# A change to a kernel

A Trainium2 kernel in Tile. Each change is traced through the code before it is run; then its result is given, and at the end why.

## The inputs

From the reference program:

~~~python
D_MODEL = 2048
BATCH = 1
SEQ = 512
DEPTH = 1
N_META = 16
CHUNK = 128
PAD = CHUNK - N_META
A_HEADS = 8
A_DK = 64
A_DV = 2 * A_DK
Q_W = A_HEADS * 2 * A_DK
V_W = A_HEADS * A_DV
D_SSM = D_MODEL
S_HEADDIM = 64
S_HEADS = D_SSM // S_HEADDIM
S_GROUPS = 4
S_HPG = S_HEADS // S_GROUPS
S_STATE = 128
S_CONV = 4
CONV_DIM = D_SSM + 2 * S_GROUPS * S_STATE
SPLIT_SIZES = [Q_W, Q_W, V_W, V_W, D_SSM, CONV_DIM, S_HEADS, D_MODEL, D_MODEL]
P_IN = sum(SPLIT_SIZES)
SPLIT_IDX = [int(v) for v in np.cumsum(SPLIT_SIZES)[:-1]]
EPS = 1e-6
NEG = -1e30
kernel_name = 'hybrid_diffattn_ssd_gated_merge'
_first_inputs = setup_inputs
_narrow_inputs = setup_inputs
~~~

The reference program's inputs, by name, type and shape:

~~~text
x: float32 [1, 512, 2048]
meta: float32 [16, 2048]
norm_g: float32 [1, 2048]
w_in: float32 [1, 2048, 13344]
conv_w: float32 [1, 4, 3072]
conv_b: float32 [1, 3072]
dt_bias: float32 [1, 32]
a_log: float32 [1, 32]
d_skip: float32 [1, 32]
ssm_norm_g: float32 [1, 2048]
lam_q1: float32 [1, 64]
lam_k1: float32 [1, 64]
lam_q2: float32 [1, 64]
lam_k2: float32 [1, 64]
subln_g: float32 [1, 128]
w_br_attn: float32 [1, 1024, 2048]
w_br_ssm: float32 [1, 2048, 2048]
w_out: float32 [1, 2048, 2048]
final_g: float32 [2048]
~~~

## The kernel

This version passes the check below. Parts that the changes do not touch are left out, as marked.

~~~python
from contextlib import ExitStack
import numpy as np
import concourse.bass as bass
import concourse.tile as tile
from concourse import mybir
from concourse._compat import with_exitstack
from concourse.masks import make_identity
F32 = mybir.dt.float32
F32R = mybir.dt.float32r
AF = mybir.ActivationFunctionType
ALU = mybir.AluOpType
PSUM = bass.MemoryType.PSUM
DRAM = bass.MemoryType.DRAM
P = 128
D = 2048
S = 512
M = 16
L = S + M
HL = L // 2
KT = D // P
NT = S // P
OUT = (KT, P, S)
EPS = 1e-6
NH = 8
NG = 4
HPG = 8
LAM_INIT = 0.2
FAR = 1e33
MA_FIRST = 4
C_Q, C_K, C_V, C_G, C_Z, C_X = 0, 1024, 2048, 3072, 4096, 6144
C_B, C_C, C_DT, C_MA, C_MS = 8192, 8704, 9216, 9248, 11296
ORDER = ("P1", "P6", "P7", "P4", "P2", "P3", "P5")
ORDER_FIRST = ("P1", "P2")
ORDER_REST = ("P6", "P7", "P4", "P3", "P5")
K_IN = (list(range(8)), list(range(8, 16)))
K_ATT = ([0, 2, 4, 6], [1, 3, 5, 7])
K_OUT = (list(range(0, KT, 2)), list(range(1, KT, 2)))
K_SSM = ([4 * g + j for g in range(NG) for j in range(2)], [4 * g + 2 + j for g in range(NG) for j in range(2)])
def plan():
    def gate(name, i):
        return (name, i, "S", "in", [({"ma": C_MA, "ms": C_MS, "z": C_Z}[name] + 256 * i, 256)])
    jobs = [("kva", 0, "A", "in", [(C_K, P), (C_V, P)]),
            ("ma", 0, "F", "in", [(C_MA, 256)]), ("dt", 0, "F", "dt", [(0, 32)]),
            ("ma", 1, "F", "in", [(C_MA + 256, 256)])]
    for h in range(NH):
        jobs.append(("kv", h, "S", "in", [(C_K + P * h, P), (C_V + P * h, P)]))
        jobs.append(("qg", h, "S", "in", [(C_Q + P * h, P), (C_G + P * h, P)]))
    jobs += [gate("ma", i) for i in range(2, MA_FIRST)]
    for g in range(NG):
        jobs.append(("bc", g, "S", "in", [(C_B + P * g, P), (C_C + P * g, P)]))
    for j in range(8):
        jobs.append(("xs", j, "S", "in", [(C_X + 256 * j, 256)]))
    rest = [("ma", i) for i in range(MA_FIRST, 8)] + [("ms", i) for i in range(8)]
    for g in range(NG):
        jobs += [gate("z", 2 * g), gate("z", 2 * g + 1)]
        for _ in range((2, 2, 2, 6)[g]):
            jobs.append(gate(*rest.pop(0)))
    for i in range(8):
        jobs.append(("ya", i, "F", "att", [(256 * i, 256)]))
    for i in range(8):
        jobs.append(("ys", i, "S", "ssm", [(256 * i, 256)]))
    for i in range(8):
        jobs.append(("out", i, "F" if i == 0 else "S", "out", [(256 * i, 256)]))
    return jobs
def halves(mat):
    return {"in": K_IN, "att": K_ATT, "ssm": K_SSM, "out": K_OUT}[mat]
def pack_weights(mats):
    out = []
    for _, _, form, mat, cols in plan():
# ... lines 70 to 79 left out
        else:
            if mat == "dt":
                w = np.concatenate([w, np.zeros_like(w)])
            kt = 1024 // w.shape[2]
            out.append(w.reshape(-1, kt, P, w.shape[2]).transpose(0, 2, 1, 3).reshape(-1, P, 1024))
    return np.ascontiguousarray(np.concatenate(out, axis=0))
@with_exitstack
def block_kernel(ctx, tc, t_in, out):
    nc = tc.nc
    act, dve, pool, pe, sp = nc.scalar, nc.vector, nc.gpsimd, nc.tensor, nc.sync
    wd = t_in["w_all"]
    jobs = plan()
    const = ctx.enter_context(tc.tile_pool(name="const", bufs=1))
    wp = ctx.enter_context(tc.tile_pool(name="wp", bufs=1))
    xb = ctx.enter_context(tc.tile_pool(name="xb", bufs=1))
    dram = ctx.enter_context(tc.tile_pool(name="dram", bufs=1, space=DRAM))
    pss = ctx.enter_context(tc.tile_pool(name="pss", bufs=1, space=PSUM))
    def side_ps():
        return pss.tile([P, 512], F32, tag="s", bufs=4, name="s_ps")
    def dense_ps():
        return psd.tile([P, 512], F32, tag="d", bufs=ps_bufs, name="d_ps")
    d_ths = dram.tile([KT, P, S], F32, name="d_ths")
    d_tha = dram.tile([KT, P, S], F32, name="d_tha")
    d_t1 = dram.tile([KT, P, S], F32, name="d_t1")
    d_yg = dram.tile([2, 2, P, 8, 256], F32, name="d_yg")
    d_oa = dram.tile([2, 2, P, 4, 256], F32, name="d_oa")
    d_acs = dram.tile([32, S], F32, name="d_acs")
    d_dt = dram.tile([32, L], F32, name="d_dt")
    d_x = dram.tile([24, P, L], F32, name="d_x")
    d_sz = dram.tile([KT, P, S], F32, name="d_sz")
    tiles_of = []
    n_tiles = 0
    for _, _, form, mat, _ in jobs:
        n = 2 if form == "A" else {"att": 2, "dt": 1}.get(mat, 4)
        tiles_of.append(list(range(n_tiles, n_tiles + n)))
        n_tiles += n
    WB = 5
    wt = {}
    wstate = {"next": 0, "done": 0}
    def pump(most=1 << 30):
        while wstate["next"] < min(wstate["done"] + WB, n_tiles, most):
            i = wstate["next"]
            w = wp.tile([P, 1024], F32, tag="w", bufs=WB, name="w")
            sp.dma_start(w, wd[i])
            wt[i] = w
            wstate["next"] += 1
    def release(n=1):
        wstate["done"] += n
        pump()
    def split(src, n=512):
        h = wp.tile([P, 512], F32R, tag="wh", bufs=5, name="wh")
        l = wp.tile([P, 512], F32R, tag="wl", bufs=5, name="wl")
        act.activation(h[:, :n], src, AF.Copy)
        dve.tensor_tensor(l[:, :n], src, h[:, :n].bitcast(F32), ALU.subtract)
        return h, l
    def padd(dst, a, b):
        pool.tensor_tensor(dst, a, b, ALU.add)
    def psub(dst, a, b):
        pool.tensor_tensor(dst, a, b, ALU.subtract)
    def vsub(dst, a, b):
        dve.tensor_tensor(dst, a, b, ALU.subtract)
    def vadd(dst, a, b):
        dve.tensor_tensor(dst, a, b, ALU.add)
    def pmul(dst, a, b):
        pool.tensor_tensor(dst, a, b, ALU.mult)
    tasks, active = [], []
    pace = {"space": 3, "since": 1 << 30, "max": 3, "steps": 1}
    def run_side():
        pace["since"] += 1
        if tasks and len(active) < pace["max"] and pace["since"] >= pace["space"]:
            active.append(tasks.pop(0))
            pace["since"] = 0
        for g in list(active):
            if next(g, 0) is not None:
                active.remove(g)
    def drain():
        while tasks or active:
            run_side()
    xv = {}
    TOK = {"P1": "B11", "P5": "T1", "P6": "T2", "P7": "T3", "P4": "T4", "P2": "B21", "P3": "B22"}
    parity = [0]
    def strassen(ji, width, lo, dst, fin, end=None, first=None):
        mat = jobs[ji][3]
        kp = 4 if mat == "att" else 8
        nu = kp // 4
        st = {}
        def block(b, u):
            at = {"A11": 0, "A21": 1, "A22": 2, "A12": 3}[b] * nu + u
            return wt[tiles_of[ji][at // 2]][:, (at % 2) * 512:(at % 2 + 1) * 512]
        def ahead(b, u):
            return wt[tiles_of[first][("A11", "A12").index(b)]][:, u * 512:(u + 1) * 512]
        def sums(p, u):
            us = slice(u * 512, (u + 1) * 512)
            pump()
            if p == "P6":
                if u == 0:
                    parity[0] ^= 1
                    for i in range(2):
                        st[("S1", "S2")[i]] = wp.tile([P, 1024], F32, tag=("S", "So")[i ^ parity[0]], bufs=1, name="S")
                vadd(st["S1"][:, us], block("A21", u), block("A22", u))
                vsub(st["S2"][:, us], st["S1"][:, us], block("A11", u))
            elif p == "P7":
                vsub(block("A21", u), block("A11", u), block("A21", u))
            elif p == "P3":
                vsub(block("A12", u), block("A12", u), st["S2"][:, us])
        def prep(p, u, block=block):
            pump()
            if p in ("P5", "P6"):
                return split(st["S1" if p == "P5" else "S2"][:, u * 512:(u + 1) * 512])
            r = split(block({"P1": "A11", "P7": "A21", "P4": "A22", "P2": "A12", "P3": "A12"}[p], u))
            if u == nu - 1:
                release(({"P1": 1, "P2": 1} if block == ahead else {"P7": 2, "P4": 1, "P3": 1}).get(p, 0))
            return r
        def ctile(tag):
            st[tag] = wp.tile([P, HL], F32, tag={"u4": "c1"}.get(tag, tag), bufs=1, name=tag)
            return st[tag][:, :width]
        def place(f, n, a, b=None):
            d = dst(f, n)
            for e, i, j in (d if isinstance(d, list) else [(d, width - d.shape[-1], width)]):
                if b is None:
                    act.activation(e, a[:, i:j], AF.Copy)
                else:
                    vadd(e, a[:, i:j], b[:, i:j])
            return d
        def quadrant(f, n, a, b=None):
            d = place(f, n, a, b)
            later(lambda: fin(f, n, d), 0 if end else 1)
        def post(p, ps):
            a = ps[:, :width]
            if p == "P1":
                act.activation(ctile("c1"), a, AF.Copy)
            elif p == "P6":
                vadd(ctile("u2"), a, st["c1"][:, :width])
                if first is not None:
                    quadrant(0, 0, st["u3"])
            elif p == "P7":
                vadd(ctile("u3"), a, st["u2"][:, :width])
            elif p == "P4":
                quadrant(1, 0, a, st["u3"])
            elif p == "P2":
                if first is not None:
                    vadd(ctile("u3"), a, st["c1"][:, :width])
                else:
                    quadrant(0, 0, a, st["c1"])
            elif p == "P3":
                vadd(ctile("u4"), a, st["u2"][:, :width])
                if end:
                    end(0, 1, st["u4"][:, :width])
                    end(1, 1, st["u3"][:, :width])
            else:
                ds = [place(f, 1, a, st[b]) for f, b in ((1, "u3"), (0, "u4"))]
                for f, d in zip((1, 0), ds):
                    later(lambda f=f, d=d: fin(f, 1, d), 0 if end else 1)
        def mm(p, u, h, l):
            if u == 0:
                st["ps"] = dense_ps()
            ps = st["ps"]
            xh, xl = xv[TOK[p]]
            for k in range(4):
                kk = 4 * u + k
                ks = slice(k * P, (k + 1) * P)
                for i, (a, x) in enumerate(((h, xh), (h, xl), (l, xh))):
                    pe.matmul(ps[:, :width], lhsT=a[:, ks], rhs=x[:, kk, lo:lo + width],
                              start=(kk == 0 and i == 0), stop=(kk == kp - 1 and i == 2))
            if u == nu - 1:
                later(lambda: post(p, ps))
        def unit(p, u, part):
            src = ahead if part is ORDER_FIRST else block
            return (lambda: sums(p, u)), (lambda: prep(p, u, src)), (lambda hl: mm(p, u, *hl))
        for part in (ORDER,) if first is None else (ORDER_FIRST, ORDER_REST):
            for p in part:
                for u in range(nu):
                    yield unit(p, u, part)
    def plain(ji, evac, lo=0, width=256, banks=None):
        mat = jobs[ji][3]
        nc_ = len(tiles_of[ji])
        st = {}
        def prep(c, u):
            pump()
            r = split(wt[tiles_of[ji][c]][:, u * 512:(u + 1) * 512])
            if u == 1:
                release(1)
            return r
        def tok(kk):
            if mat in ("att", "out"):
                return ("B11", "B12") if kk % 2 == 0 else ("B21", "B22"), kk // 2
            return ("B11", "B12") if kk < 8 else ("B21", "B22"), kk % 8
        def mm(c, u, h, l):
            first, last = c == 0 and u == 0, c == nc_ - 1 and u == 1
            if first:
                st["b"] = banks() if banks else [dense_ps() for _ in range(4)]
            for f in range(2):
                for n in range(2):
                    b = st["b"][2 * f + n]
                    for k in range(2):
                        q, ki = tok(4 * c + 2 * u + k)
                        xh, xl = xv[q[n]]
                        cs = slice(k * 2 * P + f * P, k * 2 * P + (f + 1) * P)
                        for i, (a, x) in enumerate(((h, xh), (h, xl), (l, xh))):
                            pe.matmul(b[:, :width], lhsT=a[:, cs], rhs=x[:, ki, lo:lo + width],
                                      start=(first and k == 0 and i == 0), stop=(last and k == 1 and i == 2))
                    if last:
                        evac(f, n, b[:, :width])
        for c in range(nc_):
            for u in range(2):
                yield None, (lambda c=c, u=u: prep(c, u)), (lambda hl, c=c, u=u: mm(c, u, *hl))
    SUMS, LOOK = 2, 3
    summed, waiting, posts = [], [], []
    def later(fn, units=1):
        if units == 0:
            fn()
        else:
            posts.append([units, fn])
    def run_posts():
        due, rest = [], []
        for e in posts:
            e[0] -= 1
            (rest if e[0] >= 0 else due).append(e)
        posts[:] = rest
        for _, fn in due:
            fn()
    def run_unit():
        hl, mm, beside, after = waiting.pop(0)
        mm(hl)
        run_posts()
        if after is not None:
            later(after, 6)
        if beside:
            for _ in range(pace["steps"]):
                run_side()
    def prepare():
        prep, *rest = summed.pop(0)
        waiting.append((prep(), *rest))
        if len(waiting) > LOOK:
            run_unit()
    def dense(units, beside=True, after=None, before=None):
        units = list(units)
        for i, (sums, prep, mm) in enumerate(units):
            if len(summed) >= SUMS:
                prepare()
            if before and i in before:
                before[i]()
            if sums:
                sums()
            summed.append((prep, mm, beside, after if i == len(units) - 1 else None))
    def flush_units():
        while summed:
            prepare()
        while waiting:
            run_unit()
    def flush():
        flush_units()
        while posts:
            run_posts()
    job_at = {(j[0], j[1]): ji for ji, j in enumerate(jobs)}
    def cload(name, shape, pl=None):
        t = (pl or const).tile(shape, F32, name=f"c_{name}")
        sp.dma_start(t, t_in[name])
        return t
    def xslot(pl, tag, shape):
        n = shape[0] * shape[1]
        t = pl.tile([P, 8 * (256 if pl is yp else HL)], F32R, tag=tag, bufs={"x": 8, "y": 6}[tag], name=tag)
        return t[:, :n].rearrange("p (k n) -> p k n", k=shape[0])
    def xsplit(dst, src, ks, eng=dve):
        h, l = dst
        act.activation(h[:, ks], src, AF.Copy)
        eng.tensor_tensor(l[:, ks], src, h[:, ks].bitcast(F32), ALU.subtract)
    gn = cload("norm_g", [P, KT])
    actx = ExitStack()
    yp = None
    ps_bufs = 3
    psd = actx.enter_context(tc.tile_pool(name="psd", bufs=1, space=PSUM))
    pso = actx.enter_context(tc.tile_pool(name="pso", bufs=1, space=PSUM))
    xt = actx.enter_context(tc.tile_pool(name="xt", bufs=1))
    gq = actx.enter_context(tc.tile_pool(name="gq", bufs=2))
    stx = ExitStack()
    st0 = stx.enter_context(tc.tile_pool(name="st0", bufs=1))
    xw = [xslot(xb, "x", (1, D))[:, 0].bitcast(F32) for _ in range(2)]
    xw += [xslot(xt, "y", (1, D))[:, 0].bitcast(F32) for _ in range(2)]
    rb = xslot(xt, "y", (2, HL)).bitcast(F32)
    for v in ("B11", "B22", "B21"):
        xv[v] = tuple(xslot(xb, "x", (8, HL)) for _ in range(2))
    xv["B12"] = tuple(xslot(xt, "y", (8, HL)) for _ in range(2))
    mw = wp.tile([P, 1024], F32, tag="S", bufs=1, name="S")
    quad = {v: st0.tile([P, 8, HL], F32, tag="q" + v, name=f"q_{v}") for v in ("B11", "B12", "B21", "B22")}
    QI = {"B11": 0, "B12": 1, "B22": 2, "B21": 3}
    q11, q12, q22, q21 = (quad[v] for v in ("B11", "B12", "B22", "B21"))
    HK = (slice(0, 4), slice(4, 8))
    def quad_load(v):
        for ks in HK:
            sp.dma_start(quad[v][:, ks], t_in["xT"][QI[v], :, ks])
    def token_load(t):
        sp.dma_start(xw[t], t_in["x"][t * P:(t + 1) * P])
# ... lines 373 to 375 left out
    token_load(1)
    quad_load("B11")
    pump(1)
    quad_load("B21")
    pump(2)
    token_load(2)
    token_load(3)
    quad_load("B12")
    pump(4)
    quad_load("B22")
    lv = st0.tile([P, 4, 64], F32, name="lv")
    sp.dma_start(lv, t_in["lam"])
    gat = cload("subln_g", [P, 1])
    ident = const.tile([P, P], F32, name="ident")
    make_identity(nc, ident)
    ones = const.tile([P, 1], F32, name="ones")
    pool.memset(ones, 1.0)
    mhalf = const.tile([P, 8], F32, name="mhalf")
    pool.memset(mhalf, -0.5)
    r5 = const.tile([P, NT + 1], F32, name="r5")
    ss = const.tile([P, NT + 1, 2], F32, name="ss")
    s5 = const.tile([P, NT + 1], F32, name="s5")
    nlam = const.tile([P, 1], F32, name="nlam")
    ls = const.tile([P, 2], F32, name="ls")
    dve.memset(ss, 0.0)
    MC = 2
    def squares(x, at, col, i):
        act.activation(x, x, AF.Square, accum_out=ss[at, col, i:i + 1])
    def token_scale(n):
# ... lines 405 to 418 left out
        for j in range(2):
            c = 2 * n + j + n
            pe.matmul(ps[:, j * P:(j + 1) * P], lhsT=r5[:, c:c + 1].to_broadcast([P, P]), rhs=ident,
                      start=True, stop=True)
        act.activation(rb[:, n, 8:], ps[:, :2 * P], AF.Copy)
        if n == 0:
            ps = side_ps()
            pe.matmul(ps[:, :M], lhsT=r5[:M, MC:MC + 1].to_broadcast([M, P]), rhs=ident[:M, :M],
                      start=True, stop=True)
            act.activation(rb[:, :, :8], ps[:, :M].rearrange("p (n t) -> p n t", n=2), AF.Copy)
    def raw(v, ks):
        g0, n = 8 * (int(v[1]) - 1), int(v[2]) - 1
        for k in range(ks.start, ks.stop):
            q = quad[v][:, k]
            dve.scalar_tensor_tensor(q, q, gn[:, g0 + k:g0 + k + 1], rb[:, n], ALU.mult, ALU.mult)
        xsplit(xv[v], quad[v][:, ks], ks)
    def x_t(v, d, p, m):
        for ks in HK:
            vsub(d[:, ks], p[:, ks], m[:, ks])
            xsplit(xv[v], d[:, ks], ks)
    def late(v, d, p, m):
        xv[v] = tuple(xslot(*((xb, "x") if v == "T1" else (xt, "y")), (8, HL)) for _ in range(2))
        x_t(v, d, p, m)
    def lam():
        for i in range(2):
            dve.tensor_tensor(lv[:, i, :], lv[:, 2 * i, :], lv[:, 2 * i + 1, :], ALU.mult)
        dve.tensor_reduce(ls, lv[:, 0:2, :], mybir.AxisListType.X, ALU.add)
        act.activation(ls, ls, AF.Exp)
        dve.scalar_tensor_tensor(nlam, ls[:, 1:2], -LAM_INIT, ls[:, 0:1], ALU.add, ALU.subtract)
        dve.tensor_scalar(gat, gat, 0.5 * (1.0 - LAM_INIT), None, ALU.mult)
    def natural(t, n):
        return [(t[:, 8 * n:8 * n + 8], 0, 8), (t[:, M + 256 * n:M + 256 * (n + 1)], 8, HL)]
    def gate_job(name, idx, spill):
        th = {}
        def dst(f, n):
            if f not in th:
                th[f] = gq.tile([P, S], F32, tag="gth", bufs=2, name="gth")
            return th[f][:, 256 * n:256 * (n + 1)]
        def fin(f, n, d):
            def squash():
                act.activation(d, d, AF.Tanh, scale=0.5)
                act.activation(d, d, AF.Copy, scale=0.5, bias=0.5)
                if n == 1:
                    sp.dma_start(spill[2 * idx + f], th[f])
            later(squash, 1)
        return strassen(job_at[name, idx], 256, 8, dst, fin)
    def plain_gate(idx):
        th = {}
        def evac(f, n, b):
            if n == 0:
                th[f] = gq.tile([P, S], F32, tag="gth", bufs=2, name="gth")
            d = th[f][:, 256 * n:256 * (n + 1)]
            if f == 0:
                act.activation(d, b, AF.Tanh, scale=0.5)
            else:
                dve.tensor_copy(d, b)
            def squash():
                if f == 1:
                    act.activation(d, d, AF.Tanh, scale=0.5)
                act.activation(d, d, AF.Copy, scale=0.5, bias=0.5)
                if n == 1:
                    sp.dma_start(d_tha[2 * idx + f], th[f])
            later(squash, 2)
        return list(plain(job_at["ma", idx], evac, 8, 256, lambda: [dense_ps() for _ in range(3)] + [side_ps()]))
    sel = const.tile([P, 32], F32, name="sel")
    padd(sel, ident[:, 0:32], ident[:, 32:64])
    for j in (2, 3):
        padd(sel, sel, ident[:, 32 * j:32 * j + 32])
    dtc = st0.tile([P, L], F32, tag="xh", name="xh")
    def dt_mm(w):
        for n in range(2):
            ps = side_ps()
            for k in range(KT):
                x = quad[(("B11", "B12") if k < 8 else ("B21", "B22"))[n]]
                j = k % 4
                pe.matmul(ps[32 * j:32 * j + 32, :HL], lhsT=w[:, 32 * k:32 * k + 32], rhs=x[:, k % 8],
# ... lines 495 to 497 left out
        def summed():
            for n in range(2):
                ns = slice(HL * n, HL * (n + 1))
                ps = side_ps()
                pe.matmul(ps[:32, :HL], lhsT=sel, rhs=dtc[:, ns], start=True, stop=True)
                act.activation(dtc[:32, ns], ps[:32, :HL], AF.Copy)
                sp.dma_start(d_dt[:, 8 * n:8 * n + 8], dtc[:32, HL * n:HL * n + 8])
                sp.dma_start(d_dt[:, M + 256 * n:M + 256 * (n + 1)], dtc[:32, HL * n + 8:HL * (n + 1)])
        later(summed, 2)
    def kv_job(hd, tiles, first=None):
        def dst(f, n):
            return natural(tiles["vT" if f else "kT"], n)
        return strassen(job_at["kv", hd], HL, 0, dst, lambda f, n, d: None, first=first)
    def dt_tile():
        pump()
        return wt[tiles_of[job_at["dt", 0]][0]]
    kv0 = {}
    kv0_units = list(kv_job(0, kv0, job_at["kva", 0]))
    ma0, ma1 = plain_gate(0), plain_gate(1)
    def begin():
        token_scale(0)
        raw("B11", HK[0])
    def second():
        token_scale(1)
        raw("B12", HK[0])
    dense(kv0_units[:4] + ma0[:5] + [(None, dt_tile, dt_mm)] + ma0[5:] + ma1 + kv0_units[4:8], before={
        0: begin, 1: lambda: raw("B11", HK[1]), 2: lambda: raw("B21", HK[0]), 3: lambda: raw("B21", HK[1]),
        5: second, 7: lambda: raw("B12", HK[1]), 9: lambda: raw("B22", HK[0]), 11: lambda: raw("B22", HK[1]),
        15: lambda: late("T1", q11, q12, q11), 17: lambda: late("T2", q11, q22, q11),
        20: lam, 22: lambda: late("T3", q12, q22, q12)})
    late("T4", q11, q21, q11)
    stx.close()
    atx = ExitStack()
    ab = atx.enter_context(tc.tile_pool(name="att", bufs=2))
    tb = ab.tile([P, 912], F32, tag="tb", bufs=1, name="tb")
    def qg_job(hd, qT, sg):
        def dst(f, n):
            return (sg if f else qT)[:, 256 * n:256 * (n + 1)]
        def fin(f, n, d):
            if f == 1:
                th = ab.tile([P, 256], F32, tag="gt", bufs=2, name="gt")
                act.activation(th, d, AF.Tanh, scale=0.5)
                later(lambda: dve.scalar_tensor_tensor(d, th, 1.0, d, ALU.add, ALU.mult))
        return strassen(job_at["qg", hd], 256, 8, dst, fin)
    def qk_parts(hd, qT, kT, qs, ks, kl):
        lo_, hi_ = slice(0, 64), slice(64, 128)
        scale = -0.125 * 2.0 ** (hd + 1)
        act.activation(qs[lo_, 0], qT[lo_], AF.Copy, scale=scale)
        act.activation(qs[hi_, 1], qT[hi_], AF.Copy, scale=scale)
        yield
        dve.scalar_tensor_tensor(qs[hi_, 0], qT[lo_], scale, qs[lo_, 0].bitcast(F32), ALU.mult, ALU.subtract)
        dve.scalar_tensor_tensor(qs[lo_, 1], qT[hi_], scale, qs[hi_, 1].bitcast(F32), ALU.mult, ALU.subtract)
        act.activation(ks[lo_, 0], kT[lo_], AF.Copy)
        act.activation(ks[hi_, 1], kT[hi_], AF.Copy)
        yield
        dve.tensor_tensor(kl[lo_], kT[lo_], ks[lo_, 0].bitcast(F32), ALU.subtract)
        dve.tensor_tensor(kl[hi_], kT[hi_], ks[hi_, 1].bitcast(F32), ALU.subtract)
        act.activation(ks[hi_, 0], kT[lo_], AF.Copy)
        act.activation(ks[lo_, 1], kT[hi_], AF.Copy)
        yield
    def attn_rows(hd, i, qs, ks, kl, vt, hs):
        slope = 2.0 ** -(hd + 1)
        n = M + (i + 1) * P
        n0 = min(n, 512)
        to = P * (3 - i)
        if i == 0:
            hs["sm"] = ab.tile([P, 2, NT], F32, tag="sm", bufs=2, name="sm")
            hs["o"] = pso.tile([P, NT, P], F32, tag="o", bufs=1, name="o_ps")
        sm, o_ps = hs["sm"], hs["o"]
        mn = ab.tile([P, 4], F32, tag="mn", bufs=3, name="mn")
        pr, pq = [], {}
        def scores(*maps):
            rows = slice(i * P, (i + 1) * P)
            todo = []
            for m in maps:
                pq[m] = [side_ps(), side_ps() if n > n0 else None]
                todo += [(m, ps, a, b) for ps, a, b in ((pq[m][0], 0, max(n0, 256)), (pq[m][1], n0, n))
                         if ps is not None]
            for m, ps, a, b in todo:
                pe.matmul(ps[:, :b - a], lhsT=qs[:, m, rows], rhs=ks[:, m, a:b], start=True, stop=False)
            for m, ps, a, b in todo:
                ms = slice(64 * m, 64 * m + 64)
                pe.matmul(ps[:, :b - a], lhsT=qs[ms, m, rows], rhs=kl[ms, a:b], start=False, stop=True)
        def biased(m):
            s_ = ab.tile([P, L], F32, tag="sc", bufs=SC, name="sc")
            dve.tensor_tensor_reduce(out=s_[:, :n0], in0=pq[m][0][:, :n0], in1=tb[:, to:to + n0], scale=1.0,
                                     scalar=FAR, op0=ALU.add, op1=ALU.min, accum_out=mn[:, m:m + 1])
            if n > n0:
                dve.tensor_tensor_reduce(out=s_[:, n0:n], in0=pq[m][1][:, :n - n0], in1=tb[:, to + n0:to + n], scale=1.0,
                                         scalar=FAR, op0=ALU.add, op1=ALU.min, accum_out=mn[:, 2 + m:3 + m])
            pr.append(s_)
# ... lines 589 to 607 left out
        cc = ab.tile([P, 1], F32, tag="cc", bufs=2, name="cc")
# ... lines 609 to 613 left out
        at = ab.tile([P, 4, P], F32, tag="at", bufs=1, name="at")
        ax = ab.tile([M, P], F32, tag="ax", bufs=1, name="ax")
# ... lines 616 to 628 left out
    def attn_out(hd, sg, hs):
        for _ in range(4):
            yield
        sm, o_ps = hs["sm"], hs["o"]
        ssq = ab.tile([P, NT], F32, tag="ssq", bufs=2, name="ssq")
        r0 = ab.tile([P, NT], F32, tag="r0", bufs=2, name="r0")
        og = ab.tile([P, NT, P], F32, tag="at", bufs=1, name="og")
# ... lines 636 to 654 left out
    def v_tokens(vT, vt):
        ps = side_ps()
        for j in range(4):
            pe.transpose(ps[:, j * P:(j + 1) * P], vT[:, j * P:(j + 1) * P], ident)
        px = side_ps()
        pe.transpose(px[:M, :P], vT[:, 4 * P:], ident)
        yield
        act.activation(vt[:, 0:4, :], ps, AF.Copy)
        act.activation(vt[:M, 4, :], px[:M, :P], AF.Copy)
        yield
    SC = 2
    def head_tasks(hd, qT, kT, vT, vt, sg):
        hs = {}
        qs = ab.tile([P, 2, S], F32R, tag="qs", bufs=1, name="qs")
        ks = ab.tile([P, 2, L], F32R, tag="ks", bufs=1, name="ks")
        kl = ab.tile([P, L], F32R, tag="kl", bufs=1, name="kl")
        tasks.append(v_tokens(vT, vt))
        tasks.append(qk_parts(hd, qT, kT, qs, ks, kl))
        for i in range(NT):
            tasks.append(attn_rows(hd, i, qs, ks, kl, vt, hs))
        tasks.append(attn_out(hd, sg, hs))
    for hd in range(NH):
        qT = ab.tile([P, S], F32, tag="qT", bufs=1, name="qT")
        kT = ab.tile([P, L], F32, tag="kT", bufs=1, name="kT")
        vT = ab.tile([P, L], F32, tag="vT", bufs=1, name="vT")
        vt = ab.tile([P, 5, P], F32, tag="vt", bufs=1, name="vt")
        sg = (ab.tile([P, S], F32, tag="sg", bufs=1, name="sg") if hd % 2 else
              gq.tile([P, S], F32, tag="gth", bufs=2, name="sg"))
# ... lines 683 to 691 left out
        dense(qg_job(hd, qT, sg), after=lambda a=(hd, qT, kT, vT, vt, sg): head_tasks(*a))
# ... lines 693 to 697 left out
    with tc.tile_pool(name="conv", bufs=2) as sb:
# ... lines 699 to 702 left out
        def conv(raw, ft):
            v = sb.tile([P, L], F32, tag="cv", bufs=3, name="cv")
            th = sb.tile([P, L], F32, tag="cth", bufs=2, name="cth")
            def taps():
                for j in (2, 1, 0):
                    dve.scalar_tensor_tensor(v, raw[:, j:j + L], cw[:, ft, j:j + 1], v, ALU.mult, ALU.add)
            def gated():
                dve.scalar_tensor_tensor(v, th, 1.0, v, ALU.add, ALU.mult)
                sp.dma_start(d_x[ft], v)
# ... lines 712 to 715 left out
        def conv_job(ji, fts):
            raws = {}
            def dst(f, n):
                if f not in raws:
                    raws[f] = sb.tile([P, L + 3], F32, tag="raw", bufs=4, name="raw")
                    pool.memset(raws[f][:, 0:3], 0.0)
                return natural(raws[f][:, 3:], n)
            def fin(f, n, d):
                if n == 1:
                    later(lambda: conv(raws[f], fts[f]), f)
            return strassen(ji, HL, 0, dst, fin)
# ... lines 727 to 732 left out
    ssc = sctx.enter_context(tc.tile_pool(name="ssc", bufs=1))
    sb = sctx.enter_context(tc.tile_pool(name="ssd", bufs=2))
    tri = ssc.tile([P, P], F32, name="tri")
# ... lines 736 to 743 left out
    dtx = sb.tile([P, 8 * P], F32, tag="mm", bufs=2, name="mm")[:32, :L]
    sp.dma_start(dtx, d_dt)
    dtk = ssc.tile([P, 5, 32], F32, name="dtk")
    acs = ssc.tile([P, 5, 32], F32, name="acs")
    eac = ssc.tile([P, 5, 32], F32, name="eac")
    dec = ssc.tile([P, 5, 32], F32, name="dec")
    dds = ssc.tile([P, 5, 32], F32, name="dds")
# ... lines 751 to 760 left out
    act.activation(e5, e5, AF.Exp, scale=-1.0)
# ... lines 762 to 789 left out
    acT = sb.tile([P, 8 * P], F32, tag="mm", bufs=2, name="mm")[:32, :S]
    act.activation(acT, ps[:32, :], AF.Copy)
    sp.dma_start(d_acs, acT)
    def z_job(idx):
        th, sz = {}, {}
        def dst(f, n):
            if f not in sz:
                sz[f] = gq.tile([P, S], F32, tag="gth", bufs=2, name="gth")
            return sz[f][:, 256 * n:256 * (n + 1)]
        def fin(f, n, d):
            t = sb.tile([P, 256], F32, tag="zt", bufs=1, name="zt")
            def gated():
                dve.scalar_tensor_tensor(d, t, 1.0, d, ALU.add, ALU.mult)
                if n == 1:
                    sp.dma_start(d_sz[2 * idx + f], sz[f])
            act.activation(t, d, AF.Tanh, scale=0.5)
            later(gated)
        return strassen(job_at["z", idx], 256, 8, dst, fin)
    def ssd_group(g):
        hs = slice(g * HPG, (g + 1) * HPG)
        fs_ = slice(4 * g, 4 * g + 4)
        def bc(ap2):
            return ap2.unsqueeze(2).to_broadcast([ap2.shape[0], HPG, 64])
        def v3(ap2):
            return ap2.rearrange("p (h d) -> p h d", h=HPG)
        def load(c):
# ... lines 816 to 818 left out
            r["x"] = sb.tile([P, 4, P], F32, tag="lx", bufs=2, name="lx")
            r["bc"] = sb.tile([P, 2, P], F32, tag="lb", bufs=2, name="lb")
# ... lines 821 to 823 left out
            if c > 0:
                r["mm"] = sb.tile([P, HPG, P], F32, tag="mm", bufs=2, name="mm")
                sp.dma_start(r["mm"], d_acs[hs, (c - 1) * P:c * P].unsqueeze(0).to_broadcast([P, HPG, P]))
                r["ea"] = sb.tile([P, 4, P], F32, tag="ea", bufs=1, name="ea")
# ... lines 828 to 832 left out
        def chunk(c):
# ... lines 834 to 851 left out
            if c < NT:
                btok = sb.tile([P, P], F32, tag="btok", bufs=1, name="btok")
                act.activation(btok[:n], pb[:n, 0:P], AF.Copy)
            if c > 0:
                cbm = sb.tile([P, P], F32, tag="cbm", bufs=1, name="cbm")
                dve.tensor_tensor(cbm, pb[:, P:2 * P], tri, ALU.mult)
                xdt = sb.tile([P, 512], F32, tag="xdt", bufs=1, name="xdt")
                dve.tensor_tensor(v3(xdt), v3(ps), bc(dtk[:, c, hs]), ALU.mult)
            if c < NT:
                xdd = sb.tile([P, 512], F32, tag="xdd", bufs=1, name="xdd")
# ... lines 862 to 873 left out
            if c > 0:
                gz = sb.tile([P, 4, P], F32, tag="lz", bufs=2, name="lz")
# ... lines 876 to 881 left out
            if c < NT:
                st_ps = side_ps()
                pe.matmul(st_ps, lhsT=btok[:n], rhs=xdd[:n], start=True, stop=True)
                s_new = sb.tile([P, 512], F32, tag="state", bufs=2, name="state")
# ... lines 886 to 889 left out
            if c > 0:
                y = sb.tile([P, 512], F32, tag="y", bufs=1, name="y")
# ... lines 892 to 914 left out
            pq = pso.tile([P, P], F32, tag="o", bufs=1, name="n_ps")
            pe.matmul(pq[:, 0:1], lhsT=y[:, :P], rhs=ones, start=True, stop=True)
            yield
            sq = sb.tile([P, 1], F32, tag="sq", bufs=2, name="sq")
# ... lines 919 to 921 left out
            pr = pso.tile([P, P], F32, tag="o", bufs=1, name="n_ps")
# ... lines 923 to 933 left out
    oq = {}
    def att_quarter(v):
        s_ = xslot(xb, "x", (8, 256))
        xatt[v] = (s_[:, 0:4], s_[:, 4:8])
        for o in (slice(0, 2), slice(2, 4)):
            xsplit(xatt[v], oq[v][:, o], o)
    xatt = {}
    pace["space"] = 10
    order = [j[:2] for j in jobs]
    rest = order[order.index(("z", 0)):order.index(("ya", 0))]
    for name, i in rest[:-1]:
        if name == "z":
            dense(z_job(i), after=(lambda g=i // 2: ssd_group(g)) if i % 2 else None)
        else:
            dense(gate_job(name, i, d_tha if name == "ma" else d_ths))
    drain()
    sctx.close()
    yst = actx.enter_context(tc.tile_pool(name="yst", bufs=1))
    for v, (kh, t) in (("B11", (0, 0)), ("B12", (0, 1)), ("B21", (1, 0)), ("B22", (1, 1))):
        oq[v] = yst.tile([P, 4, 256], F32, name=f"oq{v}")
        sp.dma_start(oq[v], d_oa[kh, t])
    name, i = rest[-1]
    dense(gate_job(name, i, d_ths), before={8 + j: (lambda v=v: att_quarter(v))
                                            for j, v in enumerate(("B11", "B12", "B21", "B22"))})
    flush()
    xv.update(xatt)
    actx.close()
    ps_bufs = 4
    psd = ctx.enter_context(tc.tile_pool(name="psd2", bufs=1, space=PSUM))
    yp = ctx.enter_context(tc.tile_pool(name="yp", bufs=1))
    gp = ctx.enter_context(tc.tile_pool(name="gp", bufs=2))
    def mtile(name):
        return yp.tile([P, 8, 256], F32, tag="m", bufs=4, name=name)
    def ya_job(idx):
        t = {}
        def evac(f, n, b):
            if n == 0:
                t[f] = gp.tile([P, S], F32, tag=("cth", "cv")[idx % 2], bufs=2, name="cth")
                sp.dma_start(t[f], d_tha[2 * idx + f])
            d = t[f][:, 256 * n:256 * (n + 1)]
            dve.tensor_tensor(d, b, d, ALU.mult)
            if n == 1:
                sp.dma_start(d_t1[2 * idx + f], t[f])
        return plain(job_at["ya", idx], evac)
    def ys_job(idx, mq):
        t = {}
        def dst(f, n):
            if f not in t:
                t[f] = (gp.tile([P, S], F32, tag="cth", bufs=2, name="cth"),
                        gp.tile([P, S], F32, tag="cv", bufs=2, name="cv"))
                sp.dma_start(t[f][0], d_ths[2 * idx + f])
                sp.dma_start(t[f][1], d_t1[2 * idx + f])
            return mq[f, n][:, idx]
        def fin(f, n, d):
            ns = slice(256 * n, 256 * (n + 1))
            pmul(d, d, t[f][0][:, ns])
            vadd(d, d, t[f][1][:, ns])
        return strassen(job_at["ys", idx], 256, 0, dst, fin)
    xy = {v: tuple(xslot(yp, "y", (8, 256)) for _ in range(2)) for v in ("B11", "T1", "T2")}
    def ssm_operands():
        parts = [slice(0, 4), slice(4, 8)]
        qs = []
        for kh, t in ((0, 0), (0, 1), (1, 1), (1, 0)):
            qs.append(mtile("yq"))
            for o in parts:
                sp.dma_start(qs[-1][:, o], d_yg[kh, t][:, o])
                yield
        y11, y12, y22, y21 = qs
        for v, d, (p, m) in (("B11", y11, (None, None)), ("T1", y11, (y12, y11)), ("T2", y11, (y22, y11)),
                             ("T3", y12, (y22, y12)), ("T4", y11, (y21, y11)), ("B21", y21, (None, None)),
                             ("B22", y22, (None, None))):
            if v not in xy:
                xy[v] = tuple(xslot(xb, "x", (8, 256)) for _ in range(2))
            for o in parts:
                if p is not None:
                    (psub if v in ("T3", "T2") else vsub)(d[:, o], p[:, o], m[:, o])
                xsplit(xy[v], d[:, o], o)
                yield
    prep_ys = ssm_operands()
    tasks.append(prep_ys)
    for i in range(8):
        dense(ya_job(i))
    flush()
    drain()
    xv.update(xy)
    mq = {fn: mtile(f"mq{fn[0]}{fn[1]}") for fn in ((1, 1), (1, 0), (0, 0), (0, 1))}
    m11, m12, m21, m22 = mq[0, 0], mq[0, 1], mq[1, 0], mq[1, 1]
    xo = {}
    def out_operand(v, *parts):
        if v not in xo:
            xo[v] = tuple(xslot(yp, "y", (8, 256)) if v in ("B11", "B12", "B21", "T4") else xslot(xb, "x", (8, 256))
                          for _ in range(2))
        d, p, m = {"B11": (m11, None, None), "B12": (m12, None, None), "B21": (m21, None, None),
                   "B22": (m22, None, None), "T1": (m11, m12, m11), "T2": (m11, m22, m11),
                   "T3": (m12, m22, m12), "T4": (m11, m21, m11)}[v]
        for o in parts:
            if p is not None:
                (psub if v in ("T2", "T3") else vsub)(d[:, o], p[:, o], m[:, o])
            xsplit(xo[v], d[:, o], o, pool if v == "B22" and o.start == 0 and p is None else dve)
    QV = ("B11", "B12", "B21", "B22")
    early = {7 + 2 * j: (lambda v=v: out_operand(v, slice(0, 3), slice(3, 6))) for j, v in enumerate(QV)}
    for i in range(8):
        dense(ys_job(i, mq), before=early if i == 7 else None)
    flush()
    for v in QV:
        out_operand(v, slice(6, 8))
    xv.update(xo)
    def late_operand(v):
        out_operand(v, slice(0, 4), slice(4, 8))
        xv[v] = xo[v]
    fg = cload("final_g", [P, KT], gp)
    sqa = gp.tile([P, 2, 256], F32, tag="cv", bufs=2, name="sqa")
    sqs = gp.tile([P, 2, 256], F32, tag="cv", bufs=2, name="sqs")
    pool.memset(sqa, 0.0)
    res = []
    def out_job(idx):
        xr = []
        for f in range(2):
            xr.append(gp.tile([P, 2, 256], F32, tag="cth", bufs=2, name="xr"))
# ... lines 1053 to 1055 left out
        def dst(f, n):
            if len(res) <= idx // 2:
                res.append(yp.tile([P, 4, S], F32, tag="m", bufs=4, name="res"))
            return res[-1][:, 2 * (idx % 2) + f, 256 * n:256 * (n + 1)]
        add = vadd if idx == 7 else padd
        def finish(f, n, d, at=1):
            ft = 2 * idx + f
            sq = sqs[:, (f + n) % 2]
            def summed():
                add(sqa[:, n], sqa[:, n], sq)
                act.activation(d, d, AF.Copy, scale=fg[:, ft:ft + 1])
                if idx == 7 and f == 0:
                    final(n)
            later(lambda: act.activation(sq, d, AF.Square), at if idx < 7 else 0)
            later(summed, at + 1 if idx < 7 else 0)
        def residual(f, n, d):
            add(d, d, xr[f][:, n])
        def fin(f, n, d):
            if idx < 7 or n == 0:
                residual(f, n, d)
            later(lambda: finish(f, n, d), 0 if idx == 7 else 1)
        def evac(f, n, b):
            d = dst(f, n)
            vadd(d, b, xr[f][:, n])
            finish(f, n, d, 1 + 2 * f)
# ... lines 1081 to 1083 left out
    def final(n):
        fr = gp.tile([P, 2], F32, tag="fr", bufs=2, name="fr")
        rf = (gp if n == 0 else wp).tile([P, HL], F32, tag=("rf", "c1")[n], bufs=1, name="rf")[:, :256]
# ... lines 1087 to 1095 left out
        act.activation(rf, pb[:, :256], AF.Copy)
        def scale(q, a, b, eng):
            r = res[q][:, a:b, 256 * n:256 * (n + 1)]
            eng.tensor_tensor(r, r, rf.unsqueeze(1).to_broadcast([P, b - a, 256]), ALU.mult)
            sp.dma_start(out[4 * q + a:4 * q + b, :, 256 * n:256 * (n + 1)].rearrange("f p t -> p f t"), r)
# ... lines 1101 to 1109 left out
    early = {0: {0: "T1", 2: "T2", 4: "T3"}, 1: {1: "T4"}}
    for i in range(8):
        dense(out_job(i), before={k: (lambda v=v: late_operand(v)) for k, v in early.get(i, {}).items()})
# ... lines 1113 to 1139 left out
def kernel(**inputs):
# ... lines 1141 to 1144 left out
    for name, a in _laid_out(inputs).items():
        arrays[f"in_{name}"] = a
        t_in[name] = nc.dram_tensor(f"in_{name}", a.shape, mybir.dt.from_np(a.dtype), kind="ExternalInput").ap()
    out = nc.dram_tensor("out_0", OUT, F32, kind="ExternalOutput").ap()
# ... lines 1149 to 1153 left out
~~~

## The check

Each version is built for the chip and then run in the instruction-level simulator with its race detector on. The run must end, and the outputs must be finite and agree with the reference within bounds. A version can fail by a data race, a semaphore race, a deadlock, NaN or inf, wrong values, a read of memory that it has not written, or a refusal by the build. The simulator fills memory that was never written with NaN and refuses most reads of bytes that still belong to an earlier tile. Tile gives a tile its slot at its first write; tiles of one tag take their slots in the order in which the code first writes them, while other ready work may be reordered; a deadlock over slots is found when the kernel is built. The race detector takes semaphore waits and drains, with what follows from them, as order. Queue order serves between TensorE's matmuls and transposes, except in the row-tile case below; on another engine it does not order a compute instruction's write after an earlier compute instruction's read, whatever the distance. It also counts as data races, when nothing orders them, two engines on one PSUM bank and 32-partition quadrant, reads included; two matmuls from different row tiles of one tiling mode into one bank and quadrant; and two Pool instructions in which different Q7 cores both read or both write the same 16 partitions, the cores being counted from each operand's start partition. A wait on an engine's compute instruction covers its earlier compute instructions. Most reads of SBUF or PSUM bytes last written under another tensor's name are refused, padding included.

## Change 1, to the kernel above

~~~diff
--- before.py
+++ after.py
@@ -83,10 +83,23 @@
             kt = 1024 // w.shape[2]
             out.append(w.reshape(-1, kt, P, w.shape[2]).transpose(0, 2, 1, 3).reshape(-1, P, 1024))
     return np.ascontiguousarray(np.concatenate(out, axis=0))
+class InOrder:
+    def __init__(self, tc, engine):
+        self.tc, self.engine, self.last = tc, engine, None
+    def __getattr__(self, name):
+        op = getattr(self.engine, name)
+        def issue(*args, **kw):
+            r = op(*args, **kw)
+            if self.last is not None:
+                self.tc.add_manual_dep(r.ins, self.last, mybir.DependencyInfo(
+                    mybir.DependencyClass.NoSync, mybir.DependencyReason.DATA), reason="in order")
+            self.last = r.ins.name
+            return r
+        return issue
 @with_exitstack
 def block_kernel(ctx, tc, t_in, out):
     nc = tc.nc
-    act, dve, pool, pe, sp = nc.scalar, nc.vector, nc.gpsimd, nc.tensor, nc.sync
+    act, dve, pool, pe, sp = (InOrder(tc, nc.scalar), InOrder(tc, nc.vector), InOrder(tc, nc.gpsimd), InOrder(tc, nc.tensor), InOrder(tc, nc.sync))
     wd = t_in["w_all"]
     jobs = plan()
     const = ctx.enter_context(tc.tile_pool(name="const", bufs=1))
@@ -229,7 +242,7 @@
             else:
                 ds = [place(f, 1, a, st[b]) for f, b in ((1, "u3"), (0, "u4"))]
                 for f, d in zip((1, 0), ds):
-                    later(lambda f=f, d=d: fin(f, 1, d), 0 if end else 1)
+                    later(lambda f=f, d=d: fin(f, 1, d), 0 if end else 3 - 2 * f)
         def mm(p, u, h, l):
             if u == 0:
                 st["ps"] = dense_ps()
@@ -303,7 +316,7 @@
         mm(hl)
         run_posts()
         if after is not None:
-            later(after, 6)
+            later(after, 4)
         if beside:
             for _ in range(pace["steps"]):
                 run_side()
@@ -542,18 +555,18 @@
     def qk_parts(hd, qT, kT, qs, ks, kl):
         lo_, hi_ = slice(0, 64), slice(64, 128)
         scale = -0.125 * 2.0 ** (hd + 1)
+        act.activation(ks[lo_, 0], kT[lo_], AF.Copy)
+        act.activation(ks[hi_, 1], kT[hi_], AF.Copy)
         act.activation(qs[lo_, 0], qT[lo_], AF.Copy, scale=scale)
         act.activation(qs[hi_, 1], qT[hi_], AF.Copy, scale=scale)
-        yield
-        dve.scalar_tensor_tensor(qs[hi_, 0], qT[lo_], scale, qs[lo_, 0].bitcast(F32), ALU.mult, ALU.subtract)
-        dve.scalar_tensor_tensor(qs[lo_, 1], qT[hi_], scale, qs[hi_, 1].bitcast(F32), ALU.mult, ALU.subtract)
-        act.activation(ks[lo_, 0], kT[lo_], AF.Copy)
-        act.activation(ks[hi_, 1], kT[hi_], AF.Copy)
         yield
         dve.tensor_tensor(kl[lo_], kT[lo_], ks[lo_, 0].bitcast(F32), ALU.subtract)
         dve.tensor_tensor(kl[hi_], kT[hi_], ks[hi_, 1].bitcast(F32), ALU.subtract)
         act.activation(ks[hi_, 0], kT[lo_], AF.Copy)
         act.activation(ks[lo_, 1], kT[hi_], AF.Copy)
+        yield
+        dve.scalar_tensor_tensor(qs[hi_, 0], qT[lo_], scale, qs[lo_, 0].bitcast(F32), ALU.mult, ALU.subtract)
+        dve.scalar_tensor_tensor(qs[lo_, 1], qT[hi_], scale, qs[hi_, 1].bitcast(F32), ALU.mult, ALU.subtract)
         yield
     def attn_rows(hd, i, qs, ks, kl, vt, hs):
         slope = 2.0 ** -(hd + 1)
~~~

### Trace

1. The diff, hunk by hunk.
- Hunk 1: new class `InOrder`. Every call on an engine adds a NoSync manual dependency between the new instruction and the previous one on that engine. It wraps act, dve, pool, pe and sp.
- Hunk 2: in `post` for P5, the delay of `fin(f, 1, d)` goes from 1 to `3 - 2 * f`. For f=1 it stays 1, for f=0 it becomes 3. It touches tags "zt", "gth", "raw", "cth", "cv", "m" and the spills.
- Hunk 3: `later(after, 6)` becomes `later(after, 4)`. It moves `head_tasks` and `ssd_group`, the readers of `d_sz`, `sg` and `qT`.
- Hunk 4: `qk_parts` reordered, k parts first, q low parts last. It touches `qs`, `ks`, `kl`.

2. Counting rule of `later`. `run_posts` decrements each entry and fires it once the count is below 0. Entries added while due functions run are appended after `posts[:] = rest`, so they are first decremented in the next run. Let U be the last unit of a job (P5, u=1).
- `mm` adds `post` with 1 before the `run_posts` of U: count 0 at U, fires at U+1.
- An entry added at run T from inside a post with count n fires at T+n+1.
- `after` is added after the `run_posts` of U with count a and fires at U+a+1.

3. P5 timeline, old and new.
- `post("P5")` at U+1, which places both quadrants.
- Old: `fin(1,1)` and `fin(0,1)` at U+3, `after` at U+7.
- New: `fin(1,1)` at U+3, `fin(0,1)` at U+5, `after` at U+5.
- List order at U+5: `after` was appended at U, `fin(0,1)` at U+1, so `after` runs first.

4. `qg_job` with `head_tasks`. Does a task read something not yet written?
- `fin` acts only `if f == 1`, so the later `fin(0,1)` does nothing.
- `qT[:, 256:512]` is written by `place(0, 1, ...)` at U+1, before U+5.
- `sg`: tanh at U+3, gate product at U+5. `head_tasks` only appends generators, and `attn_out` is the last of seven tasks and yields four times first.
- This place is closed by `if f == 1`.

5. `z_job` with `after=(lambda g=i // 2: ssd_group(g)) if i % 2`. For g=0 the job is z1.
- `fin(0,1)` at U+5 issues the tanh into `zt` and `later(gated)`.
- `gated` fires at U+7 and holds `sp.dma_start(d_sz[2 * idx + f], sz[f])`, which is `d_sz[2]`.
- For f=1: `gated` and the store of `d_sz[3]` at U+5, as before.
- Old: both stores at U+5, `ssd_group` at U+7. New: `ssd_group(0)` at U+5, the store of `d_sz[2]` at U+7. The group now starts two units before its last z tile is spilled.

6. Does a read of `d_sz[2]` get traced before U+7? The only z consumer visible is `gz = sb.tile([P, 4, P], F32, tag="lz", ...)`, under `if c > 0` in `chunk`.
- Chunk 0 has no `gz`.
- `run_side` runs once per unit at `steps` 1 and starts a task only when `pace["since"] >= pace["space"]`, with `pace["space"] = 10`.
- If chunks are tasks started in order, chunk 0 starts at U+5 at the earliest and chunk 1 at U+15, well after U+7.
- The printed part of `load` allocates "lx", "lb", "mm", "ea" and reads `d_acs`, not `d_sz`.
- The lines that load `gz` and queue the chunks are left out, so the margin rests on the printed `c > 0` and spacing of 10.

7. Slot "zt", `bufs=1`, under forced order. Could a write wait on a release that stands behind it in a queue?
- Units of a job are numbered 0 to 13: P4 ends at 7, P2 at 9, P5 at 13 = U.
- `fin(1,0)` at 10, gated at 12. `fin(0,0)` at 12: its entry was appended at 10 by post P2, which ran after `fin(1,0)` (appended at 8) had appended `gated`. So gated precedes the new tanh.
- New: `fin(1,1)` at 16, gated at 18. `fin(0,1)` at 18: its entry dates from 14, `gated` from 16, so the second `zt` tile's tanh on act is traced before the first tile's reader on dve.
- The tanh waits for the slot, which waits for dve `gated` of f=1. Between the two in trace order at run 18 stand only due entries appended between 14 and 16.
- Next job's posts: P1 post is appended at its unit 1 (run 15) and fires at 16. P6 post is appended at its unit 3 (run 17) and fires at 18, after `gated` in the list. Neither sits between.
- `gated` f=1 depends on the tanh at 16 and on earlier dve work, none of which needs the tanh at 18. `ssd_group` ran before both. No cycle forms.
- The old order had both tanhs at 16 and the first `gated` at 18, with units 17 and 18 in between. There dve `split` subtracts wait on act copies queued behind the blocked tanh, which would be a cycle under `InOrder`. The delay of 3 removes exactly that window.

8. Slot "gt", `bufs=2`: two tiles per job, at 10 and 16, read at 12 and 18. Never more than one is live.

9. Slot "gth", `bufs=2`. A job writes tile f=1 first (post P4, run 8) and tile f=0 second (post P2, run 10).
- The previous job's spills in its own numbering: f=1 at 18, f=0 at 20 (`squash` or `gated`, two runs after fin).
- The next job's first writes fall at 14+8 = 22 and 24. Both spills are traced earlier.
- The `sg` tiles on this tag are released by `attn_out`, whose lines are left out.

10. Conv, ys and out jobs.
- Conv: `conv(raws[0])` moves from 16 to 18 (`later(..., 0)` runs at once), and `conv(raws[1])` is at 18. With "raw" 4, "cv" 3 and "cth" 2 slots, two tiles fit.
- ys: `fin(0,1)` at 18 releases `t[0]`, and the next `dst` comes at 22. `early` reads indices 0 to 5 during job 7. Index 5 finished long before, and `flush()` precedes `slice(6, 8)`.
- out: the `sqs` half is `(f + n) % 2`. `fin(1,1)` uses half 0 and `fin(0,1)` uses half 1, so they do not meet. The loads of `xr` and the `end` argument are left out.

11. `qk_parts`. Each read follows its write:
- `ks[lo_, 0]` and `ks[hi_, 1]` come before the `kl` subtractions.
- `qs[lo_, 0]` and `qs[hi_, 1]` come before the two `scalar_tensor_tensor`.
- Both SBUF inputs of each dve op start on the same partition (0 or 64).
- There are still three yields, and the last write still falls on the third `next`. The old third step wrote `kl` and the swapped `ks`, the new one writes the `qs` low parts. With `space` 3, `attn_rows(0)` starts three runs after `qk_parts`, one run after its last write.

12. `InOrder` itself. The call passes `r.ins` first and the previous name second. The signature names these `from_inst, to_inst.name`, and the types match. If the edge ran backwards it would cycle with data edges. The sibling `issue_after` speaks of an edge to `ins` from the later instructions, which matches the order used here. The edges add no memory access and remove no semaphore. After the first five, weight tiles are loaded only after a `release`, once an earlier tile has been read. Tasks now start two units earlier, so the `bufs=1` tags "qs", "ks", "kl", "vt" are rewritten sooner, in code that is partly left out.

13. Weighing. No fault is certain in the printed lines. The possible ones are, first, a slot deadlock under forced order in the unprinted attention or SSD code, and second, an early read of `d_sz`. The riskiest access is the `gz` load against the store of `d_sz[2]` at U+7. It is closed by `if c > 0` together with `pace["space"] = 10`. The forecast is a pass.

Verdict before the run: it passes the check (chance of passing: 62 in 100).

### Result

The version deadlocked.

~~~text
DeadlockException: Deadlock detected!
Tile x_17344 (needed by I-17345, InstActivation from kernel.py::92) is waiting for a slot of tag 'x' (without tag= or offset=, a tile's tag is its name) of pool 'xb' (bufs=8); all of that tag's slots are held by x_102, x_103, x_104, x_105, x_17294, x_17323, x_541, x_542.
If the tiles on a line above must be live at the same time, raise bufs= for their tag or give some of them another tag.
  line 1162, in kernel: with tile.TileContext(nc, schedule_with_timeline_sim=True) as tc:
~~~

## Trying a fix

Tag x of pool xb has 8 slots. By creation order x_102 to x_105 are likely the B22 and B21 pairs; x_541 and x_542 are likely T1; x_17294 and x_17323 are the first two attention quarters, in B11's old slots. x_17344 is the third, written by ACT at unit 10. dense prepares only unit i - 2 there, so the split of unit 9, P2's last read of B21, stands behind it on ACT. InOrder fixes that order, so B21 is never released. A slot-taking copy must follow the splits its release needs. Two other places slip alike: ssm_operands writes its B21 while all of xatt is still needed by ya, and out_operand("B21") at unit 11 needs the y slots of T1, read by units 12 and 13. Tracing all three after flush() keeps InOrder.

~~~diff
--- before.py
+++ after.py
@@ -968,6 +968,8 @@
     name, i = rest[-1]
     dense(gate_job(name, i, d_ths), before={8 + j: (lambda v=v: att_quarter(v))
-                                            for j, v in enumerate(("B11", "B12", "B21", "B22"))})
+                                            for j, v in enumerate(("B11", "B12"))})
     flush()
+    for v in ("B21", "B22"):
+        att_quarter(v)
     xv.update(xatt)
     actx.close()
@@ -1016,4 +1018,6 @@
                              ("T3", y12, (y22, y12)), ("T4", y11, (y21, y11)), ("B21", y21, (None, None)),
                              ("B22", y22, (None, None))):
+            while v == "B21" and not ya_done:
+                yield
             if v not in xy:
                 xy[v] = tuple(xslot(xb, "x", (8, 256)) for _ in range(2))
@@ -1023,4 +1027,5 @@
                 xsplit(xy[v], d[:, o], o)
                 yield
+    ya_done = []
     prep_ys = ssm_operands()
     tasks.append(prep_ys)
@@ -1028,4 +1033,5 @@
         dense(ya_job(i))
     flush()
+    ya_done.append(True)
     drain()
     xv.update(xy)
@@ -1045,8 +1051,10 @@
             xsplit(xo[v], d[:, o], o, pool if v == "B22" and o.start == 0 and p is None else dve)
     QV = ("B11", "B12", "B21", "B22")
-    early = {7 + 2 * j: (lambda v=v: out_operand(v, slice(0, 3), slice(3, 6))) for j, v in enumerate(QV)}
+    early = {7 + 2 * j: (lambda v=v: out_operand(v, slice(0, 3), slice(3, 6))) for j, v in enumerate(QV)
+             if v != "B21"}
     for i in range(8):
         dense(ys_job(i, mq), before=early if i == 7 else None)
     flush()
+    out_operand("B21", slice(0, 3), slice(3, 6))
     for v in QV:
         out_operand(v, slice(6, 8))
~~~

After each flush() every split and matmul that reads the old operands is already traced, so the copies wait only on earlier work. No tile is added and the operand values stay the same. T4 at unit 1 of out job 1 needs B12's slots, but job 0's last split is traced just before it. The main risk is another forced-order cycle in the left-out output code, or a race that the build's deadlock hid. Chance of passing: 77 in 100.

The patched version passed the check.

The pass confirms that `InOrder` can stay once the copies are traced after `flush()`; no hunk was tested alone, and the patched version was not run on a chip. The patch cures the fault by tracing those copies later than before. One correction: `split` reads the weights, not B21. `rhs=x[:, kk, lo:lo + width]` in the matmul reads it, and that matmul needs the `split`.

## Why change 1 failed

A tile's first write waits for a slot. Under a forced queue order, the readers that free this slot must not need anything traced later on the writing engine. The rule follows from slots being given at first write and from the edges of `InOrder`. Before the change the same lines passed, because Tile could move a ready `split` ahead of the waiting copy.

On a chip. The build stops while the instructions are being ordered, so no program exists and nothing reaches a chip.

The trace in hindsight. Step 12 closed `InOrder` with "The edges add no memory access and remove no semaphore." That left out whether other tags survive forced order. Apart from "gt", steps 7 to 10 tested only tags touched by hunks 2 to 4, although hunk 1 binds every tag in the kernel. No step visited tag "x" or `att_quarter`, and step 10 looked at `early` in the last ys job only for what it reads.

The printed code was enough: `bufs={"x": 8, "y": 6}[tag]`, the operand pairs, `TOK`, `before={8 + j: ...}` and `SUMS, LOOK = 2, 3`. Step 7's own test, a blocked act write with `split` copies behind it, finds the fault here.

Step 13 is false in "No fault is certain in the printed lines" and in placing the deadlock risk in unprinted code. Its second suspicion, an early read of `d_sz`, was not tested by the first run, which stopped at the build. The patched version keeps that timing and passed, so it is no fault for this check.

To carry over. When a change forces trace order on an engine, check every tag with limited `bufs`, edited or not: at each new tile's first write count the live tiles. If the tag is full, check that the accesses that free a slot need neither the waiting write itself nor anything traced later on the writing engine.
